# A change to a kernel

A Trainium2 kernel in raw Bass. Each change is traced through the code before it is run; then its result is given, and at the end why.

## The inputs

From the reference program:

~~~python
D_MODEL = 2048
BATCH = 1
SEQ = 1024
DEPTH = 1
FOX_HEADS = 8
FOX_HEAD_DIM = 128
FOX_WIDTH = FOX_HEADS * FOX_HEAD_DIM
SWA_Q_HEADS = 16
SWA_KV_HEADS = 4
SWA_HEAD_DIM = 64
SWA_GROUP = SWA_Q_HEADS // SWA_KV_HEADS
SWA_WIDTH = SWA_Q_HEADS * SWA_HEAD_DIM
SWA_KV_WIDTH = SWA_KV_HEADS * SWA_HEAD_DIM
WINDOW = 128
Q_BLOCK = 128
LN_EPS = 1e-5
NEG_INF = -1e30
DEEPNORM_ALPHA = (2.0 * DEPTH) ** 0.25
DEEPNORM_BETA = (8.0 * DEPTH) ** -0.25
_SPLIT_SIZES = (FOX_WIDTH, FOX_WIDTH, FOX_WIDTH, FOX_HEADS,
                SWA_WIDTH, SWA_KV_WIDTH, SWA_KV_WIDTH,
                FOX_WIDTH, SWA_WIDTH,
                D_MODEL, D_MODEL)
IN_WIDTH = sum(_SPLIT_SIZES)
SPLIT_IDX = tuple(int(v) for v in np.cumsum(_SPLIT_SIZES)[:-1])
kernel_name = "hybrid_fox_swa_gated_deepnorm_adaln"
_drawn_inputs = setup_inputs
def setup_inputs(seed: int = 0) -> dict:
    key = jax.random.key(seed)
    ks = jax.random.split(key, 13)
    f32 = jnp.float32
    nrm = lambda k, shape, s: jax.random.normal(k, shape, f32) * s
    x = nrm(ks[0], (BATCH, SEQ, D_MODEL), 1.0)
    c = nrm(ks[1], (BATCH, D_MODEL), 1.0)
    w_ada = nrm(ks[2], (DEPTH, D_MODEL, 3 * D_MODEL), 0.5 * D_MODEL ** -0.5)
    b_ada = nrm(ks[3], (DEPTH, 3 * D_MODEL), 0.02)
    w_in = nrm(ks[4], (DEPTH, D_MODEL, IN_WIDTH), D_MODEL ** -0.5)
    b_f = jnp.linspace(2.0, 7.0, FOX_HEADS, dtype=f32)[None, :] + nrm(ks[5], (DEPTH, FOX_HEADS), 0.1)
    attn_sinks = nrm(ks[6], (DEPTH, SWA_Q_HEADS), 1.0)
    w_br_fox = nrm(ks[7], (DEPTH, FOX_WIDTH, D_MODEL), DEEPNORM_BETA * FOX_WIDTH ** -0.5)
    w_br_swa = nrm(ks[8], (DEPTH, SWA_WIDTH, D_MODEL), DEEPNORM_BETA * SWA_WIDTH ** -0.5)
    w_out = nrm(ks[9], (DEPTH, D_MODEL, D_MODEL), DEEPNORM_BETA * D_MODEL ** -0.5)
    ln_g = 1.0 + nrm(ks[10], (DEPTH, D_MODEL), 0.02)
    ln_b = nrm(ks[11], (DEPTH, D_MODEL), 0.02)
    return {"x": x, "c": c, "w_ada": w_ada, "b_ada": b_ada, "w_in": w_in, "b_f": b_f,
            "attn_sinks": attn_sinks, "w_br_fox": w_br_fox, "w_br_swa": w_br_swa,
            "w_out": w_out, "ln_g": ln_g, "ln_b": ln_b}
def setup_inputs(seed=0):
    import zlib
    import numpy as np
    out = dict(_drawn_inputs(seed))
    spreads = {}
    factors = {'b_ada': 8.0, 'b_f': 29.96, 'attn_sinks': 24.304, 'ln_g': 8.201, 'ln_b': 8.327}
    for name, (base, spread) in spreads.items():
        noise = np.random.default_rng([zlib.crc32(name.encode()), seed]).standard_normal(out[name].shape)
        drawn = base * np.exp(spread * noise) if base else spread * noise
        out[name] = __import__('jax').numpy.asarray(drawn.astype(out[name].dtype))
    for name, factor in factors.items():
        out[name] = (out[name] * factor).astype(out[name].dtype)
    return out
~~~

## The kernel

This version passes the check below. Parts that the changes do not touch are left out, as marked.

~~~python
from contextlib import ExitStack
import concourse.bass as bass
from concourse import mybir
F32 = mybir.dt.float32
F32R = mybir.dt.float32r
ALU = mybir.AluOpType
ACT = mybir.ActivationFunctionType
AX = mybir.AxisListType
ds = bass.ds
P = 128
D = 2048
SEQ = 1024
HALF = 512
KD = D // P
FOX_HEADS = 8
FOX_WIDTH = 1024
SWA_HEADS = 16
SWA_KV = 4
SWA_D = 64
# ... lines 20 to 25 left out
COL_REST = COL_FLOG + FOX_HEADS
# ... lines 27 to 29 left out
B_FQ = B_SV + SWA_KV * SWA_D // P
B_FK = B_FQ + FOX_WIDTH // P
B_FV = B_FK + FOX_WIDTH // P
B_G = B_FV + FOX_WIDTH // P
B_M = B_G + (FOX_WIDTH + SWA_WIDTH) // P
BLOCKS = B_M + 2 * D // P
# ... lines 36 to 41 left out
class Steps:
    def __init__(self, eng, sem):
        self.eng, self.sem, self.total, self.base, self.n = eng, sem, 0, 0, 0
    def enter(self, before=0):
        self.base, self.n = self.total + before, 0
# ... lines 47 to 49 left out
    def __call__(self, ins):
        self.n += 1
        ins.then_inc(self.sem, 1)
        self.eng.wait_ge(self.sem, self.base + self.n)
def build(nc, x, c, w_ada, b_ada, w_in, b_f, attn_sinks, w_br_fox, w_br_swa, w_out, ln_g, ln_b, out):
# ... lines 55 to 61 left out
    proj_d = nc.dram_tensor("proj_scratch", (BLOCKS, P, SEQ), F32).ap()
    o_d = nc.dram_tensor("o_scratch", (KD, P, SEQ), F32).ap()
    gate_d = nc.dram_tensor("gate_scratch", (1, D), F32).ap()
    q_heads = proj_d[B_SQ:B_SK].rearrange("b (e d) t -> d (b e) t", d=SWA_D)
    k_heads = proj_d[B_SK:B_SV].rearrange("b (e d) t -> d (b e) t", d=SWA_D)
    o_heads = o_d[FOX_HEADS:KD].rearrange("b (e d) t -> d (b e) t", d=SWA_D)
    ctx = ExitStack()
    with ctx:
# ... lines 70 to 73 left out
        def sb(name, shape, dt=F32, scope=ctx):
            return scope.enter_context(nc.sbuf_tensor(name, shape, dt))
# ... lines 76 to 84 left out
        def load_chunk(sp, n, slot, source, first=False):
            if not first:
                sp.wait_ge(chunk_lo, n - 1)
            dst = w_raw[:, slot, :].rearrange("p (k n) -> p k n", k=source.shape[1])
            sp.dma_start(dst, source).then_inc(chunk_loaded[slot], 16)
        def split_hi(act, n, slot, loads):
# ... lines 91 to 93 left out
            nc.scalar.copy(w_hi[:, slot, :], w_raw[:, slot, :]).then_inc(chunk_hi, 1)
        def split_lo(dve, n, slot):
            dve.wait_ge(chunk_hi, n + 1)
            nc.vector.tensor_tensor(w_lo[:, slot, :], w_raw[:, slot, :], w_hi[:, slot, :].bitcast(F32),
                                    ALU.subtract).then_inc(chunk_lo, 1)
        def load_og(sp, q):
            n0, n1 = OG_GROUPS[q]
            k0 = OG_ORDER[n0]
            for half, (src, base) in enumerate(((proj_d, B_G), (o_d, 0))):
                sp.dma_start(go_in[:, n0:n1, half, :],
                             src[base + k0:base + k0 + n1 - n0, :, 0:HALF].rearrange("k p t -> p k t")
                             ).then_inc(og_in[q], 16)
        main = ExitStack()
        with main:
            psums = ExitStack()
            main.enter_context(psums)
            def pst(name, shape):
                return psums.enter_context(nc.psum_tensor(name, shape, F32))
            projP = pst("projP", [P, 2, HALF])
# ... lines 113 to 118 stand in the diff
            h_hi = sb("h_hi", [P, KD, SEQ], F32R, main)
            with ExitStack() as before_h_lo:
                xnT = sb("xnT", [P, KD, SEQ], F32, before_h_lo)
            with ExitStack() as after_h_lo:
                go_in = sb("go_in", [P, KD, 2, HALF], F32, after_h_lo)
            h_lo = sb("h_lo", [P, KD, SEQ], F32R, main)
            stage = sb("stage", [P, 2, HALF], F32, main)
            ident = sb("ident", [P, P], F32, main)
# ... lines 127 to 133 stand in the diff
            row_sum = sb("row_sum", [P, 4], F32, main)
            row_inv = sb("row_inv", [P, 4], F32, main)
            sink_exp = sb("sink_exp", [P, 4], F32, main)
# ... lines 137 to 146 left out
            with ExitStack() as s1:
                gate_raw = sb("gate_raw", [P, D], F32, s1)
                gate_acc = sb("gate_acc", [P, D], F32, s1)
                fg = [sb(f"fg{i}", [FOX_HEADS, SEQ], F32, s1) for i in range(5)]
                bf_c = sb("bf_c", [FOX_HEADS, 1], F32, s1)
# ... lines 152 to 161 left out
                s_bias = sb("s_bias", [P, 2, 4, 2, P], F32, s2)
# ... lines 163 to 167 left out
                spT_hi = sb("spT_hi", [P, 2, 4 * P], F32R, s2)
                spT_lo = sb("spT_lo", [P, 2, 4 * P], F32R, s2)
                so_st = sb("so_st", [SWA_D, 2, HALF], F32, s2)
# ... lines 171 to 177 stand in the diff
                fk_lo = sb("fk_lo", [P, SEQ], F32R, s3)
                fv_hi = sb("fv_hi", [P, 8, P], F32R, s3)
# ... lines 180 to 187 stand in the diff
            x_var = sem("x_var")
            x_std = sem("x_std")
            x_turned = sem("x_turned")
# ... lines 191 to 223 left out
            cum_hi = sem("cum_hi")
            cum_ready = sem("cum_ready")
# ... lines 226 to 232 left out
            s_biased = sem("s_biased")
# ... lines 234 to 243 left out
            s_stored = sem("s_stored")
            f_q_loaded = [sem("f_q_loaded_0"), sem("f_q_loaded_1")]
            f_kv_loaded = sem("f_kv_loaded")
            f_k_hi = sem("f_k_hi")
            f_k = sem("f_k")
# ... lines 249 to 252 left out
            f_q = sem("f_q")
# ... lines 254 to 258 left out
            f_turned = sem("f_turned")
            f_pt_hi = sem("f_pt_hi")
            f_pt = sem("f_pt")
            f_pv = sem("f_pv")
            f_half = sem("f_half")
            f_o = sem("f_o")
            f_stored = sem("f_stored")
            block = main.enter_context(nc.Block())
# ... lines 267 to 269 left out
            def _(sp):
# ... lines 271 to 304 left out
                sp.dma_start(fg[0][:], proj_d[0, 0:FOX_HEADS, :]).then_inc(fg_loaded, 16)
# ... lines 306 to 320 left out
                with sp.Fori(0, 2) as g:
                    with sp.Fori(0, 4) as m:
                        for par in range(2):
                            u = 8 * g + 2 * m + par
                            block_in(u + B_G, COL_REST + P * (u + (B_FQ - 1)))
# ... lines 326 to 332 stand in the diff
                                             ).then_inc(s_loaded[par], 16)
                                sp.dma_start(sk_raw[r], k_heads[:, ds(2 * g, 2), ds(t0, P)]
                                             ).then_inc(s_loaded[par], 16)
                            sp.dma_start(sv_raw[:, par, :], proj_d[ds(g + B_SV, 1), :, ds(t0, P)]
                                         .rearrange("a p t -> p (a t)")).then_inc(s_loaded[par], 16)
                sp.sem_inc(f_q, 2)
                for s in range(2):
                    sp.wait_ge(proj_stored[s], 16 * B_G)
                with sp.Fori(0, FOX_HEADS) as h:
                    for i in range(8):
                        if i % 2 == 0:
                            block_in(4 * h + (B_M + i // 2), 4 * P * h + (col_rest(B_M) + P * (i // 2)))
                        if i == 0:
                            sp.wait_ge(s_v, 16)
# ... lines 347 to 354 stand in the diff
                                     .rearrange("a p t -> p (a t)")).then_inc(f_q_loaded[i % 2], 16)
                load_chunk(sp, TAIL, 0, wbs_v[:, :, 0:P])
                sp.wait_ge(chunk_used, TAIL - 1)
                sp.wait_ge(s_stored, 256 + 1)
# ... lines 359 to 361 left out
                load_og(sp, 2)
            @block.gpsimd
# ... lines 364 to 377 stand in the diff
                own(nc.gpsimd.memset(gate_raw[:, 0:P], 0.0))
                own(nc.gpsimd.affine_select(out=gate_raw[:, 0:P], in_=gate_raw[:, 0:P], compare_op=ALU.is_ge,
                                            fill=NEG, base=0, pattern=[[-1, P]], channel_multiplier=1))
# ... lines 381 to 394 stand in the diff
                own(nc.gpsimd.memset(no_prev[:, 0:1], NEG))
                pool.dma_start(sinks[:], attn_sinks.broadcast_to([P, SWA_HEADS])).then_inc(small_loaded, 16)
                own(nc.gpsimd.iota(dist[:], pattern=[[-P, 2], [-1, P]], base=P, channel_multiplier=1,
                                   allow_small_or_imprecise_dtypes=True))
                own(nc.gpsimd.affine_select(out=dist[:, 1, :], in_=dist[:, 1, :], compare_op=ALU.is_ge, fill=FAR,
                                            base=0, pattern=[[-1, P]], channel_multiplier=1))
                nc.gpsimd.affine_select(out=dist[:, 0, :], in_=dist[:, 0, :], compare_op=ALU.is_gt, fill=FAR,
                                        base=0, pattern=[[1, P]], channel_multiplier=-1).then_inc(consts, 1)
                with pool.Fori(0, 32) as s:
                    pool.wait_ge(s_inv, s + 1)
                    for i in range(2):
                        w = sp_w[:, i].rearrange("p k t -> p (k t)")
                        last = nc.gpsimd.tensor_tensor(w, w, row_inv[:, i:i + 1].broadcast_to([P, 2 * P]), ALU.mult)
                    last.then_inc(s_norm, 1)
                with pool.Fori(0, FOX_HEADS) as h:
                    for i in range(8):
                        pool.wait_ge(f_inv, 8 * h + (i + 1))
                        w = fp_w[:, 0:i + 1].rearrange("p j t -> p (j t)")
                        nc.gpsimd.tensor_tensor(w, w, row_inv[:, 0:1].broadcast_to([P, (i + 1) * P]),
                                                ALU.mult).then_inc(f_norm, 1)
            @block.scalar
            def _(act):
                def ada_row_out(j, slot, first=False):
# ... lines 418 to 420 left out
                    nc.scalar.copy(ada_row[:, slot, :], (adaP if slot else oP)[0:1, 0:2 * P]
                                   ).then_inc(ada_row_ready, 1)
                def x_step(t, slot, first=False):
# ... lines 424 to 426 left out
                    for q in range(4):
                        act.wait_ge(x_turned, 4 * t + (q + 1))
                        nc.scalar.copy(xnT[:, 4 * q:4 * q + 4, ds(t * P, P)],
                                       (sP if q < 2 else tP)[:, q % 2, :].rearrange("p (j t) -> p j t", j=4)
                                       ).then_inc(xt_copied, 1)
                def modulate(j):
# ... lines 433 to 438 left out
                    nc.scalar.copy(h_hi[:, ds(j, 1), :], xnT[:, ds(j, 1), :]).then_inc(h_hi_ready, 1)
# ... lines 440 to 458 left out
                def copy_proj(b, half):
# ... lines 460 to 465 left out
                    nc.scalar.copy(stage[:, half, :], projP[:, half, :]).then_inc(proj_copied, 1)
                    act.wait_ge(proj_copied, 2 * b + (half + 1))
                    dst = proj_d[ds(b, 1), :, half * HALF:(half + 1) * HALF].rearrange("a p t -> p (a t)")
                    act.dma_start(dst, stage[:, half, :]).then_inc(proj_stored[half], 16)
# ... lines 470 to 479 left out
                nc.scalar.activation(fg[2][:], fg[1][:], ACT.Exp).then_inc(fg_exp, 1)
                with act.Fori(B_FQ, B_FQ + KD) as b:
# ... lines 482 to 488 stand in the diff
                with act.Fori(B_FQ + KD + 1, B_G) as b:
                    proj_step(b)
                def high_parts(slot, loads, u):
# ... lines 492 to 494 left out
                    nc.scalar.copy(sk_hi[:, slot], sk_raw[:]).then_inc(s_hi, 1)
                def unit(g, m, par, last=False):
# ... lines 497 to 499 left out
                    nc.scalar.copy(sv[:, par, :, 0, :], tP[:, 0, 0:P].rearrange("p (e d) -> p e d", e=2)
                                   ).then_inc(s_vt_hi, 1)
                    for e in range(2):
# ... lines 503 to 511 left out
                        for k in range(2):
                            act.wait_ge(s_turned, 2 * s + (k + 1))
                            nc.scalar.copy(spT_hi[:, k, :], tP[:, k, :]).then_inc(s_pt_hi, 1)
# ... lines 515 to 518 left out
                    act.wait_ge(s_stored, 16 * u + 1)
                    for e in range(2):
                        nc.scalar.copy(so_st[:, e, :], (oP, adaP)[e][SWA_D:P, :]).then_inc(s_half, 1)
                    act.wait_ge(s_o, 2 * u + 3)
                    act.dma_start(o_heads[:, ds(8 * g, 8), ds((2 * m + par) * P, P)],
                                  so_st[:].rearrange("d e (i t) -> d (e i) t", i=4)).then_inc(s_stored, 16)
# ... lines 525 to 532 left out
                with act.Fori(0, FOX_HEADS) as h:
                    def q_high(i):
                        act.wait_ge(f_q_loaded[i % 2], 64 * h + 16 * (i // 2 + 1))
                        act.wait_ge(f_qk, 8 * h + i + 1)
                        nc.scalar.activation(fq_hi[:], fq_raw[:, i % 2, :], ACT.Copy,
# ... lines 538 to 544 stand in the diff
                                              tP[:, k, :].rearrange("p (j t) -> p j t", j=4))
                    last.then_inc(f_vt_hi, 1)
                    turned = 0
                    for i in range(8):
# ... lines 549 to 552 left out
                        nc.scalar.activation(fp_w[:, 0:i + 1, :].rearrange("p j t -> p (j t)"),
                                             sP[:, :, :].rearrange("p a t -> p (a t)")[:, 0:(i + 1) * P], ACT.Exp,
                                             bias=neg_max[:, 0:1], accum_out=row_sum[:, 0:1]).then_inc(f_exp, 1)
                        if e == 1:
                            copy_proj(b, 0)
# ... lines 558 to 577 stand in the diff
                nc.vector.memset(c_sb[:, KD:KD + 1], 1.0).then_inc(c_one, 1)
                dve.wait_ge(ada_b_turned, 1)
                nc.vector.tensor_copy(ada_b[:, 0, :], projP[:, 0, 0:KD])
                nc.vector.tensor_scalar(ada_b[:, 1, :], projP[:, 0, KD:2 * KD], 1.0, None, ALU.add
                                        ).then_inc(ada_b_ready, 1)
                dve.wait_ge(ada_b_ready, 1)
                def ada_sum(slot, loads):
# ... lines 585 to 588 left out
                    for k in range(1, ADA_DVE):
                        ins = nc.vector.scalar_tensor_tensor(out=a, in0=w[:, k, :], scalar=c_sb[:, k:k + 1], in1=a,
                                                             op0=ALU.mult, op1=ALU.add)
# ... lines 592 to 594 left out
                def ada_take(j, slot, bank=projP):
                    dve.wait_ge(ada_turned, j + 1)
                    nc.vector.tensor_tensor(ada_s[:, ds(j, 1), :].rearrange("p a s -> p (a s)"),
                                            bank[:, slot, 0:2],
                                            ada_b[:, :, ds(j, 1)].rearrange("p s a -> p (s a)"),
                                            ALU.add).then_inc(ada_read, 1)
                def x_step(t, slot, loads, first=False):
# ... lines 602 to 608 left out
                    nc.vector.tensor_scalar(sm[:, 0:1], mv[:, 1:2], LN_EPS, None, ALU.add).then_inc(x_var, 1)
# ... lines 610 to 618 left out
                    own(nc.vector.tensor_scalar(sm[:, 3:4], sm[:, 3:4], -0.5, 1.5, ALU.mult, ALU.add))
                    own(nc.vector.tensor_tensor(sm[:, 3:4], sm[:, 3:4], sm[:, 2:3], ALU.mult))
                    nc.vector.tensor_scalar(x_t[:, slot, :], x_t[:, slot, :], mv[:, 0:1], sm[:, 3:4],
                                            ALU.subtract, ALU.mult).then_inc(x_normed, 1)
                    dve.wait_ge(x_normed, t + 1)
                def h_low(j):
                    dve.wait_ge(h_hi_ready, j + 1)
                    nc.vector.tensor_tensor(h_lo[:, ds(j, 1), :], xnT[:, ds(j, 1), :],
                                            h_hi[:, ds(j, 1), :].bitcast(F32), ALU.subtract).then_inc(h_ready, 1)
# ... lines 628 to 672 left out
                z, a, e, t, acc = [f[:] for f in fg]
                dve.wait_ge(fg_loaded, 32)
                dve.wait_ge(consts, 1)
                def gate_step(k):
                    proj_step(k + B_FQ)
                    dve.wait_ge(gate_loaded, 16 * (k + 1))
                    nc.vector.scalar_tensor_tensor(out=gate_acc[:], in0=gate_raw[:], scalar=c_sb[:, ds(k, 1)],
                                                   in1=gate_acc[:], op0=ALU.mult, op1=ALU.add).then_inc(gate_added, 1)
                    dve.wait_ge(gate_added, k + 2)
                own.enter()
                own(nc.vector.tensor_scalar(z, z, bf_c[:, 0:1], None, ALU.add))
# ... lines 684 to 690 left out
                own(nc.vector.tensor_scalar(t, e, 2.0, None, ALU.add))
# ... lines 692 to 697 left out
                own(nc.vector.tensor_scalar(acc, t, 1.0 / 15.0, None, ALU.mult))
                own.leave(3)
                gate_step(2)
                def series(n):
                    own(nc.vector.scalar_tensor_tensor(out=acc, in0=acc, scalar=1.0 / (2 * n + 1), in1=t,
                                                       op0=ALU.add, op1=ALU.mult))
# ... lines 704 to 710 left out
                own(nc.vector.scalar_tensor_tensor(out=acc, in0=acc, scalar=1.0, in1=a, op0=ALU.add, op1=ALU.mult))
                own(nc.vector.scalar_tensor_tensor(out=a, in0=acc, scalar=-2.0, in1=z, op0=ALU.mult, op1=ALU.add))
                own(nc.vector.memset(t, 1.0))
                own.leave(3)
                gate_step(6)
                nc.vector.tensor_tensor_scan(acc, t, a, 0.0, ALU.mult, ALU.add).then_inc(cum_done, 1)
# ... lines 717 to 728 stand in the diff
                for q in range(4):
                    last = nc.vector.tensor_tensor(gate_row[:, q * HALF:(q + 1) * HALF],
                                                   (sP if q < 2 else tP)[0:1, q % 2, :],
                                                   gate_row[:, q * HALF:(q + 1) * HALF], ALU.add)
# ... lines 733 to 744 left out
                def low_parts(slot, u):
                    dve.wait_ge(s_hi, u + 1)
                    top = slice(SWA_D, P)
                    nc.vector.scalar_tensor_tensor(out=sq[top], in0=sq_raw[top], scalar=SWA_D ** -0.5,
                                                   in1=sq[top].bitcast(F32), op0=ALU.mult, op1=ALU.subtract
                                                   ).then_inc(s_prep, 1)
                    low = slice(0, SWA_D)
                    nc.vector.tensor_tensor(sk_lo[:, slot], sk_raw[low], sk_hi[low, slot].bitcast(F32),
                                            ALU.subtract).then_inc(s_prep, 1)
                def unit(g, m, par, last=False):
# ... lines 755 to 757 left out
                    nc.vector.tensor_tensor(sv[:, par, :, 1, :], tP[:, 0, 0:P].rearrange("p (e d) -> p e d", e=2),
                                            sv[:, par, :, 0, :].bitcast(F32), ALU.subtract).then_inc(s_v, 1)
                    for e in range(2):
# ... lines 761 to 763 left out
                        for k in range(2):
                            now = k == par
                            if par == 0 and not now:
                                ins = nc.vector.scalar_tensor_tensor(
                                    out=sp_w[:, :, k, :], in0=sc[:, :, k, :], scalar=no_prev[:, ds(m, 1)],
                                    in1=s_bias[:, e, :, 0, :], op0=ALU.add, op1=ALU.add)
                            else:
                                ins = nc.vector.tensor_tensor(sp_w[:, :, k, :], sc[:, :, k, :],
                                                              s_bias[:, e, :, 1 if now else 0, :], ALU.add)
# ... lines 773 to 778 left out
                        nc.vector.tensor_tensor(sink_exp[:], neg_max[:], sinks[:, ds(8 * g + 4 * e, 4)],
                                                ALU.add).then_inc(s_max, 1)
                        split_lo(dve, 2 * b + (e + 1), 1 - e)
                        dve.wait_ge(s_exp, s + 1)
                        own(nc.vector.tensor_tensor(row_inv[:], row_sum[:], sink_exp[:], ALU.add))
                        nc.vector.reciprocal(row_inv[:], row_inv[:]).then_inc(s_inv, 1)
                        dve.wait_ge(s_inv, s + 1)
                        for i in range(2, 4):
                            w = sp_w[:, i].rearrange("p k t -> p (k t)")
                            ins = nc.vector.tensor_tensor(w, w, row_inv[:, i:i + 1].broadcast_to([P, 2 * P]),
                                                           ALU.mult)
                        ins.then_inc(s_norm, 1)
                        for k in range(2):
                            dve.wait_ge(s_pt_hi, 2 * s + (k + 1))
                            nc.vector.tensor_tensor(spT_lo[:, k, :], tP[:, k, :], spT_hi[:, k, :].bitcast(F32),
                                                    ALU.subtract).then_inc(s_pt, 1)
                    if not last:
                        low_parts(1 - par, u + 1)
                    for e in range(2):
                        dve.wait_ge(s_half, 2 * u + (e + 1))
                        nc.vector.tensor_tensor(so_st[:, e, :], (oP, adaP)[e][0:SWA_D, :], so_st[:, e, :], ALU.add
# ... lines 800 to 813 left out
                unit(1, 3, 0)
                unit(1, 3, 1, last=True)
                own.leave(12)
# ... lines 817 to 829 stand in the diff
                            fv_lo[:, 4 * k:4 * k + 4, :].rearrange("p j t -> p (j t)"), tP[:, k, :],
                            fv_hi[:, 4 * k:4 * k + 4, :].bitcast(F32).rearrange("p j t -> p (j t)"), ALU.subtract)
                    last.then_inc(f_v, 1)
                    turned = 0
                    for i in range(8):
# ... lines 835 to 843 left out
                        for k in range(i // 4 + 1):
                            turned += 1
# ... lines 846 to 858 stand in the diff
                    return nc.tensor.transpose(dst, src, ident[:])
                pe.wait_ge(ident_ready, 1)
# ... lines 861 to 878 left out
                def ada_chunk(j, slot, loads, first=False):
                    row = (adaP if slot else oP)[0:1, 0:2 * P]
# ... lines 881 to 958 left out
                with pe.Fori(0, 2) as g:
                    with pe.Fori(0, 4) as m:
                        for par in range(2):
                            u = 8 * g + 2 * m + par
                            b = u + B_G
                            def scores(e):
# ... lines 965 to 967 left out
                                for i in range(4):
                                    dst = sP[:, i // 2, 2 * P * (i % 2):2 * P * (i % 2 + 1)]
                                    nc.tensor.matmul(dst, sq[:, 4 * e + i, :], sk_hi[:, :, e, :],
                                                     start=True, stop=False)
                                    last = nc.tensor.matmul(dst, sq[0:SWA_D, 4 * e + i, :], sk_lo[:, :, e, :],
# ... lines 973 to 982 left out
                            def weigh(e):
# ... lines 984 to 986 left out
                                out_e = (oP, adaP)[e]
# ... lines 988 to 1009 left out
                with pe.Fori(0, FOX_HEADS) as h:
                    pe.wait_ge(f_kv_loaded, 32 * h + 32)
                    pe.wait_ge(s_pt, 64 + 1)
                    pe.wait_ge(f_pt, 12 * h + 1)
                    for j in range(8):
                        last = turn(tP[:, j // 4, (j % 4) * P:(j % 4 + 1) * P], fv_raw[:, j * P:(j + 1) * P])
                    last.then_inc(f_vt, 1)
                    turned = 0
                    for i in range(8):
# ... lines 1019 to 1022 left out
                        pe.wait_ge(f_q, 8 * h + (i + 3))
                        if i == 0:
                            pe.wait_ge(f_k, h + 2)
                            pe.wait_ge(s_biased, 32 + 1)
                        pe.wait_ge(f_exp, 8 * h + i + 1)
                        for a in range(i // 4 + 1):
                            c0, c1 = a * HALF, min((a + 1) * HALF, (i + 1) * P)
                            dst = sP[:, a, 0:c1 - c0]
                            nc.tensor.matmul(dst, fcq[:], cum_k[:, c0:c1], start=True, stop=False)
# ... lines 1032 to 1034 left out
                            for part, (q, k) in enumerate(((fq_hi, fk_hi), (fq_hi, fk_lo), (fq_lo, fk_hi))):
                                last = nc.tensor.matmul(dst, q[:], k[:, c0:c1], start=False, stop=(part == 2))
# ... lines 1037 to 1041 left out
                        for j in range(i + 1):
                            last = turn(tP[:, j // 4, (j % 4) * P:(j % 4 + 1) * P], fp_w[:, j, :])
                            if j == 3 or j == i:
# ... lines 1045 to 1058 stand in the diff
            yP = last_part.enter_context(nc.psum_tensor("yP", [P, 4, HALF], F32))
            zP = last_part.enter_context(nc.psum_tensor("zP", [P, 4, HALF], F32))
            with ExitStack() as late:
# ... lines 1062 to 1110 left out
            @block.sync
            def _(sp):
                def aux_in(nb, H):
# ... lines 1114 to 1120 stand in the diff
                for s in range(2):
                    sp.wait_ge(proj_stored[s], 16 * BLOCKS)
                aux_in(0, 0)
# ... lines 1124 to 1126 left out
                for H in range(2):
# ... lines 1128 to 1134 left out
                    with sp.Fori(0, 4) as cg:
                        for kk in range(8):
# ... lines 1137 to 1142 left out
                            if kk == 5 and H == 1:
                                sp.wait_ge(chunk_used, TAIL + 96)
                                for src, dst in ((ln_g, lng_all), (ln_b, lnb_all)):
                                    sp.dma_start(dst[:, ds(cg * HALF, HALF)],
                                                 src[0:1, ds(cg * HALF, HALF)].broadcast_to([P, HALF])
                                                 ).then_inc(ln_all_loaded, 16)
                            if kk == 3:
                                sp.wait_ge(z_read, 4 * cg + (16 * H + 4))
                                sp.dma_start(gate_sl[:], gate_d[0:1, ds(cg * HALF, HALF)].broadcast_to([P, HALF])
                                             ).then_inc(gate_slice_loaded, 16)
                            if H == 0 and kk % 2 == 0:
# ... lines 1154 to 1156 left out
                                for w, src, base in ((0, o_d, 0), (1, proj_d, B_G)):
                                    sp.dma_start(aux[:, w, :], src[ds(k + base, 1), :, HALF:SEQ]
# ... lines 1159 to 1165 left out
            def _(pool):
# ... lines 1167 to 1171 left out
                for cs in range(4):
# ... lines 1173 to 1175 left out
                    pool.dma_start(lng[:], ln_g[0:1, cols].broadcast_to([P, HALF])).then_inc(ln_loaded, 16)
                    pool.dma_start(lnb[:], ln_b[0:1, cols].broadcast_to([P, HALF])).then_inc(ln_loaded, 16)
                    for tb in range(4):
                        nc.gpsimd.tensor_scalar(z[:, tb, cols], z[:, tb, cols], z_mv[:, tb, 0:1],
                                                z_sm[:, 3, tb:tb + 1], ALU.subtract, ALU.mult
# ... lines 1181 to 1186 left out
                    for tb in range(4):
                        pool.wait_ge(pool_step_2, 8 * cs + 5 + tb)
                        nc.gpsimd.tensor_tensor(z[:, tb, cols], z[:, tb, cols], lnb[:], ALU.add
# ... lines 1190 to 1193 left out
                for tb in range(4):
# ... lines 1195 to 1199 left out
                    nc.gpsimd.tensor_tensor(z[:, tb, cols], z[:, tb, cols], lnb_all[:, cols], ALU.add
# ... lines 1201 to 1203 left out
            def _(act):
# ... lines 1205 to 1209 left out
                def og_high(n):
                    k = OG_ORDER[n]
                    act.wait_ge(og_t, n + 1)
                    nc.scalar.copy(og_hi[:, k, :], go_in[:, n, 1, :]).then_inc(og_hi_ready, 1)
# ... lines 1214 to 1216 left out
                def merged_high(nb, H):
                    act.wait_ge(t_ready, nb + (KD * H + 1))
                    nc.scalar.copy(mg_hi[:, ds(nb, 1), :].rearrange("p a t -> p (a t)"), ta
# ... lines 1220 to 1244 left out
                for H in range(2):
# ... lines 1246 to 1258 left out
                    def out_step(cg, last):
                        for kk in range(8):
                            c = 8 * cg + (TAIL + 64 * H + 32 + kk)
                            if H == 0 and kk % 2 == 0:
# ... lines 1263 to 1266 left out
                                nc.scalar.copy(og_hi[:, ds(k, 1), :].rearrange("p a t -> p (a t)"), aux[:, 0, :]
# ... lines 1268 to 1281 left out
            def _(dve):
                own = Steps(dve, dve_step_2)
                def og_low(n):
                    k = OG_ORDER[n]
                    dve.wait_ge(og_hi_ready, n + 1)
                    nc.vector.tensor_tensor(og_lo[:, k, :], go_in[:, n, 1, :], og_hi[:, k, :].bitcast(F32),
                                            ALU.subtract).then_inc(og_ready, 1)
# ... lines 1289 to 1296 left out
                def merge(nb, H):
                    dve.wait_ge(y_read, 2 * nb + (2 * KD * H + 2))
                    nc.vector.tensor_tensor(ta, ta, tb_, ALU.add).then_inc(t_ready, 1)
# ... lines 1300 to 1302 left out
                    nc.vector.tensor_tensor(mg_lo[:, ds(nb, 1), :].rearrange("p a t -> p (a t)"), ta,
                                            mg_hi[:, ds(nb, 1), :].bitcast(F32).rearrange("p a t -> p (a t)"),
                                            ALU.subtract).then_inc(mg_ready, 1)
# ... lines 1306 to 1334 left out
                def norm_scalars(H):
# ... lines 1336 to 1339 left out
                    nc.vector.tensor_scalar(z_sm[:, 0, :], z_mv[:, :, 1], LN_EPS, None, ALU.add).then_inc(z_var, 1)
# ... lines 1341 to 1345 left out
                    own(nc.vector.tensor_scalar(w, w, -0.5, 1.5, ALU.mult, ALU.add))
# ... lines 1347 to 1349 left out
                for H in range(2):
# ... lines 1351 to 1368 left out
                    def out_step(cg, last=False):
                        for kk in range(8):
# ... lines 1371 to 1373 left out
                            if H == 0 and kk % 2 == 0:
# ... lines 1375 to 1380 left out
                                nc.vector.tensor_tensor(
                                    og_lo[:, ds(k, 1), :].rearrange("p a t -> p (a t)"), aux[:, 0, :],
                                    og_hi[:, ds(k, 1), :].bitcast(F32).rearrange("p a t -> p (a t)"),
                                    ALU.subtract).then_inc(og_ready, 1)
# ... lines 1385 to 1389 left out
                        for tb in range(4):
# ... lines 1391 to 1397 left out
                            nc.vector.scalar_tensor_tensor(out=z[:, tb, cols], in0=z[:, tb, cols], scalar=ALPHA,
                                                           in1=z_tmp[:, tb, :], op0=ALU.mult, op1=ALU.add
# ... lines 1400 to 1415 left out
                for tb in range(4):
                    nc.vector.scalar_tensor_tensor(out=z[:, tb, cols], in0=z[:, tb, cols], scalar=z_mv[:, tb, 0:1],
                                                   in1=lng_all[:, cols], op0=ALU.subtract, op1=ALU.mult
                                                   ).then_inc(ln_part, 1)
                    dve.wait_ge(ln_part, tb + 1)
                    nc.vector.scalar_tensor_tensor(out=z[:, tb, cols], in0=z[:, tb, cols],
                                                   scalar=z_sm[:, 3, tb:tb + 1], in1=lnb_all[:, cols],
                                                   op0=ALU.mult, op1=ALU.add).then_inc(dve_out, 1)
# ... lines 1424 to 1491 left out
~~~

## The check

Each version is built for the chip and then run in the instruction-level simulator with its race detector on. The run must end, and the outputs must be finite and agree with the reference within bounds. A version can fail by a data race, a semaphore race, a deadlock, NaN or inf, wrong values, a read of memory that it has not written, or a refusal by the build. The simulator fills memory that was never written with NaN and refuses most reads of bytes that still belong to an earlier tile.

## Change 1, to the kernel above

~~~diff
--- before.py
+++ after.py
@@ -113,6 +113,7 @@
             sP = pst("sP", [P, 2, HALF])
             tP = pst("tP", [P, 2, HALF])
             oP = pst("oP", [P, HALF])
+            oP4 = oP[:].rearrange("p (u w t) -> p u w t", u=2, w=2)
             adaP = pst("adaP", [P, HALF])
             with ExitStack() as x_scope:
                 x_t = sb("x_t", [P, 2, D], F32, x_scope)
@@ -127,7 +128,6 @@
             ident_r = sb("ident_r", [P, P], F32R, main)
             mask_r = sb("mask_r", [P, P], F32R, main)
             cum_k = sb("cum_k", [P, SEQ], F32R, main)
-            cum_q = sb("cum_q", [P, SEQ], F32R, main)
             head_sel = sb("head_sel", [P, FOX_HEADS], F32, main)
             c_sb = sb("c_sb", [P, KD + 1], F32, main)
             neg_max = sb("neg_max", [P, 4], F32, main)
@@ -171,7 +171,6 @@
             with ExitStack() as s3:
                 fq_raw = sb("fq_raw", [P, 2, P], F32, s3)
                 fv_raw = sb("fv_raw", [P, SEQ], F32, s3)
-                fk_raw = sb("fk_raw", [P, SEQ], F32, s3)
                 fq_hi = sb("fq_hi", [P, P], F32R, s3)
                 fq_lo = sb("fq_lo", [P, P], F32R, s3)
                 fk_hi = sb("fk_hi", [P, SEQ], F32R, s3)
@@ -180,8 +179,9 @@
                 fv_lo = sb("fv_lo", [P, 8, P], F32R, s3)
                 fcq = sb("fcq", [P, P], F32R, s3)
                 fp_w = sb("fp_w", [P, 8, P], F32, s3)
-                fpT = sb("fpT", [P, 8, 2, P], F32R, s3)
-                fo_st = sb("fo_st", [P, P], F32, s3)
+                fk_raw = fp_w[:].rearrange("p j t -> p (j t)")
+                fpT = sb("fpT", [P, 8, 2, 2, P], F32R, s3)
+                fo_st = sb("fo_st", [P, 2, P], F32, s3)
             og_in = [sem(f"og_in_{q}") for q in range(len(OG_GROUPS))]
             x_loaded = [sem("x_loaded_0"), sem("x_loaded_1")]
             x_normed = sem("x_normed")
@@ -326,7 +326,7 @@
                             sp.wait_ge(s_prep, 2 * u + 1)
                             if par == 0:
                                 sp.wait_ge(gate_stored, 16)
-                                sp.wait_ge(cum_ready, 2)
+                                sp.wait_ge(cum_ready, 1)
                             t0 = (2 * m + par) * P
                             for r in (slice(0, SWA_D), slice(SWA_D, P)):
                                 sp.dma_start(sq_raw[r], q_heads[:, ds(8 * g, 8), ds(t0, P)]
@@ -347,8 +347,9 @@
                             sp.wait_ge(s_qk, 32 + 1)
                             sp.wait_ge(f_k, h + 1)
                             sp.wait_ge(f_vt, h + 1)
-                            for base, dst in ((B_FK, fk_raw), (B_FV, fv_raw)):
-                                sp.dma_start(dst[:], proj_d[ds(h + base, 1), :, :]
+                            sp.wait_ge(f_turned, 12 * h + 1)
+                            for base, dst in ((B_FK, fk_raw), (B_FV, fv_raw[:])):
+                                sp.dma_start(dst, proj_d[ds(h + base, 1), :, :]
                                              .rearrange("a p t -> p (a t)")).then_inc(f_kv_loaded, 16)
                         sp.wait_ge(f_q, 8 * h + (i + 1))
                         sp.dma_start(fq_raw[:, i % 2, :], proj_d[ds(h + B_FQ, 1), :, i * P:(i + 1) * P]
@@ -364,14 +365,14 @@
             def _(pool):
                 own = Steps(pool, pool_step)
                 for signal in (gate_added, s_prep, s_qk, s_biased, s_pt, s_o, s_stored, f_k, f_vt, f_qk, f_exp, f_pt, f_o,
-                               f_stored):
+                               f_stored, f_turned):
                     pool.sem_inc(signal, 1)
                 own.enter()
                 own(nc.gpsimd.memset(ident[:], 0.0))
                 nc.gpsimd.affine_select(out=ident[:], in_=ident[:], compare_op=ALU.not_equal, fill=1.0, base=0,
                                         pattern=[[-1, P]], channel_multiplier=1).then_inc(ident_ready, 1)
                 own(nc.gpsimd.memset(head_sel[:], 0.0))
-                for q in range(4):
+                for q in range(2):
                     own(nc.gpsimd.affine_select(out=head_sel[:], in_=head_sel[:], compare_op=ALU.not_equal, fill=1.0,
                                                 base=-32 * q, pattern=[[-1, FOX_HEADS]], channel_multiplier=1))
                 pool.wait_ge(h_ready, KD)
@@ -381,14 +382,11 @@
                 own(nc.gpsimd.tensor_copy(mask_r[:], gate_raw[:, 0:P]))
                 pool.wait_ge(ident_ready, 1)
                 own(nc.gpsimd.tensor_copy(ident_r[:], ident[:]))
-                for t in (cum_k, cum_q):
-                    own(nc.gpsimd.memset(t[:].bitcast(F32), 0.0))
-                for t, q in ((cum_q, 0), (cum_q, 32), (cum_k, 64), (cum_k, 96)):
-                    own(nc.gpsimd.memset(t[q:q + FOX_HEADS, :].bitcast(F32), 1.0))
+                own(nc.gpsimd.memset(cum_k[:].bitcast(F32), 0.0))
                 own(nc.gpsimd.memset(ones[:], 1.0))
                 nc.gpsimd.memset(gate_acc[:], 0.0).then_inc(consts, 1)
                 pool.wait_ge(gate_stored, 16)
-                pool.wait_ge(cum_ready, 2)
+                pool.wait_ge(cum_ready, 1)
                 for t in (sv, sk_hi, sk_lo):
                     own(nc.gpsimd.memset(t[:].bitcast(F32), 0.0))
                 own(nc.gpsimd.memset(no_prev[:], 0.0))
@@ -482,7 +480,6 @@
                     proj_step(b)
                 act.wait_ge(cum_done, 1)
                 nc.scalar.activation(cum_k[0:FOX_HEADS, :], fg[4][:], ACT.Copy, scale=-1.0).then_inc(cum_hi, 1)
-                nc.scalar.copy(cum_q[64:64 + FOX_HEADS, :], fg[4][:]).then_inc(cum_hi, 1)
                 proj_step(B_FQ + KD)
                 act.wait_ge(gate_ready, 1)
                 act.dma_start(gate_d, gate_row).then_inc(gate_stored, 16)
@@ -538,7 +535,7 @@
                                              scale=float(P) ** -0.5).then_inc(f_q_hi, 1)
                     q_high(0)
                     act.wait_ge(f_kv_loaded, 32 * h + 32)
-                    nc.scalar.copy(fk_hi[:], fk_raw[:]).then_inc(f_k_hi, 1)
+                    nc.scalar.copy(fk_hi[:], fk_raw).then_inc(f_k_hi, 1)
                     act.wait_ge(f_vt, h + 2)
                     for k in range(2):
                         last = nc.scalar.copy(fv_hi[:, 4 * k:4 * k + 4, :],
@@ -558,20 +555,21 @@
                         for k in range(i // 4 + 1):
                             turned += 1
                             n = min(4, i + 1 - 4 * k)
-                            act.wait_ge(f_turned, 12 * h + turned)
-                            nc.scalar.copy(fpT[:, 4 * k:4 * k + n, 0, :],
+                            act.wait_ge(f_turned, 12 * h + turned + 1)
+                            nc.scalar.copy(fpT[:, 4 * k:4 * k + n, e, 0, :],
                                            tP[:, k, 0:n * P].rearrange("p (j t) -> p j t", j=n)).then_inc(f_pt_hi, 1)
                         if i < 7:
                             q_high(i + 1)
                         if e == 1:
                             copy_proj(b, 1)
-                        act.wait_ge(f_pv, 8 * h + (i + 1))
-                        act.wait_ge(s_stored, 256 + 1)
-                        act.wait_ge(f_stored, 128 * h + 16 * i + 1)
-                        nc.scalar.copy(fo_st[:], oP[:, 0:P]).then_inc(f_half, 1)
-                        act.wait_ge(f_o, 8 * h + (i + 2))
-                        act.dma_start(o_d[ds(h, 1), :, i * P:(i + 1) * P].rearrange("a p t -> p (a t)"),
-                                      fo_st[:]).then_inc(f_stored, 16)
+                        if e == 1:
+                            act.wait_ge(f_pv, 4 * h + (i // 2 + 1))
+                            act.wait_ge(s_stored, 256 + 1)
+                            act.wait_ge(f_stored, 64 * h + 16 * (i // 2) + 1)
+                            nc.scalar.copy(fo_st[:], oP4[:, :, 0, :]).then_inc(f_half, 1)
+                            act.wait_ge(f_o, 4 * h + (i // 2 + 2))
+                            act.dma_start(o_d[ds(h, 1), :, (i - 1) * P:(i + 1) * P].rearrange("a p t -> p (a t)"),
+                                          fo_st[:].rearrange("p u t -> p (u t)")).then_inc(f_stored, 16)
             @block.vector
             def _(dve):
                 own = Steps(dve, dve_step)
@@ -717,12 +715,10 @@
                 with dve.Fori(7, KD) as k:
                     gate_step(k)
                 dve.wait_ge(cum_done, 1)
-                dve.wait_ge(cum_hi, 2)
+                dve.wait_ge(cum_hi, 1)
                 nc.vector.scalar_tensor_tensor(out=cum_k[32:32 + FOX_HEADS, :], in0=acc, scalar=-1.0,
                                                in1=cum_k[0:FOX_HEADS, :].bitcast(F32), op0=ALU.mult,
                                                op1=ALU.subtract).then_inc(cum_ready, 1)
-                nc.vector.tensor_tensor(cum_q[96:96 + FOX_HEADS, :], cum_k[0:FOX_HEADS, :].bitcast(F32), acc,
-                                        ALU.add).then_inc(cum_ready, 1)
                 proj_step(B_FQ + KD)
                 dve.wait_ge(gate_loaded, 16 * (KD + 1))
                 dve.wait_ge(gate_summed, 1)
@@ -817,13 +813,15 @@
                 with dve.Fori(0, FOX_HEADS) as h:
                     def q_low(i):
                         dve.wait_ge(f_q_hi, 8 * h + (i + 1))
-                        nc.vector.scalar_tensor_tensor(out=fq_lo[:], in0=fq_raw[:, i % 2, :], scalar=float(P) ** -0.5,
-                                                       in1=fq_hi[:].bitcast(F32), op0=ALU.mult, op1=ALU.subtract)
-                        nc.vector.tensor_scalar(fcq[:], cum_q[:, i * P:(i + 1) * P].bitcast(F32),
-                                                head_sel[:, ds(h, 1)], None, ALU.mult).then_inc(f_q, 1)
+                        low = nc.vector.scalar_tensor_tensor(out=fq_lo[:], in0=fq_raw[:, i % 2, :],
+                                                             scalar=float(P) ** -0.5, in1=fq_hi[:].bitcast(F32),
+                                                             op0=ALU.mult, op1=ALU.subtract)
+                        if i == 0:
+                            low = nc.vector.tensor_copy(fcq[:], head_sel[:, ds(h, 1)].broadcast_to([P, P]))
+                        low.then_inc(f_q, 1)
                     q_low(0)
                     dve.wait_ge(f_k_hi, h + 1)
-                    nc.vector.tensor_tensor(fk_lo[:], fk_raw[:], fk_hi[:].bitcast(F32), ALU.subtract).then_inc(f_k, 1)
+                    nc.vector.tensor_tensor(fk_lo[:], fk_raw, fk_hi[:].bitcast(F32), ALU.subtract).then_inc(f_k, 1)
                     dve.wait_ge(f_vt_hi, h + 1)
                     for k in range(2):
                         last = nc.vector.tensor_tensor(
@@ -846,13 +844,14 @@
                             n = min(4, i + 1 - 4 * k)
                             dve.wait_ge(f_pt_hi, 12 * h + turned)
                             nc.vector.tensor_tensor(
-                                fpT[:, 4 * k:4 * k + n, 1, :],
+                                fpT[:, 4 * k:4 * k + n, e, 1, :],
                                 tP[:, k, 0:n * P].rearrange("p (j t) -> p j t", j=n),
-                                fpT[:, 4 * k:4 * k + n, 0, :].bitcast(F32), ALU.subtract).then_inc(f_pt, 1)
+                                fpT[:, 4 * k:4 * k + n, e, 0, :].bitcast(F32), ALU.subtract).then_inc(f_pt, 1)
                         if i < 7:
                             q_low(i + 1)
-                        dve.wait_ge(f_half, 8 * h + (i + 1))
-                        nc.vector.tensor_tensor(fo_st[:], oP[:, P:2 * P], fo_st[:], ALU.add).then_inc(f_o, 1)
+                        if e == 1:
+                            dve.wait_ge(f_half, 4 * h + (i // 2 + 1))
+                            nc.vector.tensor_tensor(fo_st[:], oP4[:, :, 1, :], fo_st[:], ALU.add).then_inc(f_o, 1)
             @block.tensor
             def _(pe):
                 def turn(dst, src):
@@ -1045,14 +1044,16 @@
                                 last.then_inc(f_turned, 1)
                         turned += i // 4 + 1
                         proj(b, e, 36, MMS)
-                        pe.wait_ge(f_pt, 12 * h + turned + 1)
-                        pe.wait_ge(f_o, 8 * h + i + 1)
-                        for j in range(i + 1):
-                            nc.tensor.matmul(oP[:, 0:2 * P], fv_hi[:, j, :], fpT[:, j, :, :],
-                                             start=(j == 0), stop=False)
-                            last = nc.tensor.matmul(oP[:, 0:P], fv_lo[:, j, :], fpT[:, j, 0, :],
-                                                    start=False, stop=(j == i))
-                        last.then_inc(f_pv, 1)
+                        if e == 1:
+                            pe.wait_ge(f_pt, 12 * h + turned + 1)
+                            pe.wait_ge(f_o, 4 * h + (i // 2 + 1))
+                            for j in range(i + 1):
+                                u0 = 1 if j == i else 0
+                                nc.tensor.matmul(oP4[:, u0:2, :, :], fv_hi[:, j, :], fpT[:, j, u0:2, :, :],
+                                                 start=(j == 0), stop=False)
+                                last = nc.tensor.matmul(oP4[:, u0:2, 0, :], fv_lo[:, j, :], fpT[:, j, u0:2, 0, :],
+                                                        start=False, stop=(j == i))
+                            last.then_inc(f_pv, 1)
         with ExitStack() as last_part:
             def sb2(name, shape, dt=F32):
                 return sb(name, shape, dt, last_part)
@@ -1114,7 +1115,7 @@
                     for w in range(2):
                         sp.dma_start(aux[:, w, :], proj_d[ds(nb + (B_M + KD * w), 1), :, H * HALF:(H + 1) * HALF]
                                      .rearrange("a p t -> p (a t)")).then_inc(aux_loaded, 16)
-                sp.wait_ge(f_stored, 1024 + 1)
+                sp.wait_ge(f_stored, 512 + 1)
                 load_og(sp, 3)
                 load_chunk(sp, TAIL + 2, 0, wbf_v[:, :, 0:P])
                 load_og(sp, 4)
~~~

### Trace

1. Hunks in order:
- `oP4` is a view of the `oP` bank as [P, 2, 2, 128].
- `cum_q` goes.
- `fk_raw` becomes a view of `fp_w`. `fpT` gains a pair axis, and `fo_st` becomes [P, 2, P].
- `cum_ready` waits go from 2 to 1.
- SP waits for `f_turned` at 12h+1, and `f_turned` gets an initial +1.
- `head_sel` is filled at row groups 0 and 32 only. The `cum_k` rows of ones go.
- `cum_hi` drops to one increment.
- ACT, DVE and PE do PV, `f_half`, `f_o` and `f_stored` once per pair of i.
- `fcq` is copied from `head_sel` at i=0.
- The tail waits for `f_stored` 513.

2. Does dropping the query term change the values? Scores were q·k + cum[query] − cum[key]. The removed term is constant along keys, and `neg_max` and `row_sum` are per query row, so softmax cancels it. `head_sel` is 1 at p = h and p = 32+h. `cum_k[0:8]` is −cum rounded, and `cum_k[32:40]` is −cum minus that, which is the low part. The other rows are zero in both operands. The values hold.

3. `fcq` overwrite: head h writes it in `q_low(0)` after `f_q_hi` 8h+1. ACT gives that after `act.wait_ge(f_qk, 8 * h + i + 1)`, which with the initial +1 means 8h score groups are finished. Its last reader is done. `head_sel` is complete before `consts`, which DVE has waited for. `f_q` still rises once per i, and PE's i=0 wait of 8h+3 equals 2 + 8h + 1. Closed.

4. `cum_ready`: one increment, from the `cum_k[32:40]` instruction, and the printed waits ask for 1. `cum_hi` has one increment and a wait of 1. The DVE instruction reads `acc` and follows ACT's read through `cum_hi`, so the `fg` tiles of S1 are free afterwards. Waits in left-out lines cannot be judged.

5. PV by pairs. At i=1: j=0 has u0=0 and writes all 512 columns (one 2 KiB bank) with start, then the low part into w=0. j=1 has u0=1 and writes only u=1. At i=7: j=0..6 cover both queries, j=7 only u=1. Causality is right, since i−1 has blocks 0..i−1, written into e=0. A single start per bank avoids the cleared-bits hazard that the Trainium skill's PSUM page describes. 512 columns is the permitted maximum.

6. Counts: `f_pv` reaches 4 per head and ACT waits 4h+1..4h+4. `f_half` is the same. `f_o` starts at 1; PE waits 4h+1 for the first pair and ACT 4h+2. `f_stored` rises 64 per head, with first wait 1 and final value 513. They agree.

7. Even i loses PE's `f_pt` wait. Can the transposes of i+1 overwrite `tP` while DVE still reads it for i? The PE wait before those transposes is in left-out lines. They consume `fp_w` normalised by Pool, which waits `f_inv` 8h+(i+2). DVE issues that after its `fpT` subtraction of i, and its queue is strict FIFO. ACT's copy precedes that subtraction through `f_pt_hi`. The data chain closes it provided PE waits for the norm, as the data requires.

8. `fpT` reuse: i=2 rewrites e=0 after ACT at i=1 waited `f_pv`; DVE's half follows `f_pt_hi`. Ordered.

9. `fk_raw` in `fp_w`, steady state. Head h's DMA follows `f_turned` 12h+1, with 12 turns per head (4·1 + 4·2), so the last readers of `fp_w` are finished. The exp of i=0 overwrites it after scores that waited `f_k` h+2, so both reads of `fk_raw` are done. Could SP's new wait hang? Before it SP issues `block_in` for the next block and has issued `fq_raw` for i=7, so the turns of i=7 do not appear to depend on anything behind the wait. `block_in`'s body is left out.

10. First head. S2 and S3 are successive scopes, so they share addresses if allocation is stack-like, which Pool's waits before filling `sv` and `sk_hi` also indicate for S1 and S2. At h=0 the DMA into `fk_raw` is guarded by `s_v` 16, `s_qk` 32 + 1, `f_k` 1, `f_vt` 1 and `f_turned` 1. The last three are met by the initial increments. `s_qk` 33 means only that the score matmuls of s=31 are finished.

11. What lies under the new address? The old `fk_raw` was at S3 offset 5 to 9 KiB, after `fq_raw` (1 KiB) and `fv_raw` (4 KiB). That fits raw loads and `sq`, which `s_qk` protects. The new S3 offsets are:
- `fq_hi` 5, `fq_lo` 5.5, `fk_hi` 6, `fk_lo` 10, `fv_hi` 14, `fv_lo` 18, `fcq` 22;
- `fp_w` 22.5 to 26.5 KiB.

12. S2 from the shapes in use: `sq_raw` 4, `sk_raw` 1, `sv_raw` 1, `sq` 4, `sk_hi` 2, `sk_lo` 2, `sv` 2, `dist` 1, `s_bias` 8 and `sp_w` 4 KiB make about 29 KiB ahead of `spT_hi`, if all the unprinted ones stand there. Buffers dead at `s_qk` 33 are the raws, `sq`, `sk_hi` and `sk_lo` (14 KiB) and perhaps `dist`. With `s_bias` after the small buffers it ends near 25 KiB and `sp_w` follows; with some of them behind `s_bias`, a final `sp_w` is still at 25 to 29. Both overlap 22.5 to 26.5. The exact order is in left-out lines.

13. Is the live use ordered with the DMA? After the matmuls of s=31 DVE adds `s_bias[:, e, ...]` into `sp_w`, ACT takes exp, Pool and DVE multiply by `row_inv`, and PE turns `sp_w`. None of these precedes `s_qk` 33. `s_v` 16 comes at the start of that unit's DVE work. `block_in` before the waits asks at most for chunk splits of the unit's e=0 half. Nothing printed orders SP's write after these accesses. Formerly `fp_w` was first written by ACT's exp, long after them.

14. Space: `cum_q` returns 4 KiB; S3 goes from about 39 to 43.5 KiB beside an S2 of about 41. Growth is absent or tiny.

15. The arithmetic, pair counts and steady-state reuse hold. The fault met first would be at h=0: SP's key load into `fp_w` bytes against the last window unit's use of `s_bias` or `sp_w`. Only the unprinted S2 order could clear it. A data race is the forecast.

Verdict before the run: it fails with a data race (chance of passing: 30 in 100).

### Result

The version failed with a data race.

~~~text
RaceCondition: Single-core race (core 0)
WRITE(fp_w) without proper synchronization with prior op READ(s_bias) which is DVE instruction #812, but this WRITE is only synchronized with DVE instructions through #808. The current op is SDMA packets on HWDGE queue of SP (qSPDynamicHW) engines 0,1,2,3,4,5,6,7,8,9,10,11,12,13,14,15 (#281 on engine 0).
Prior Instruction I-3263 : DVE TensorTensor out=[dt.float32@sp_w_set+128:[[1024, 128], [256, 4], [1, 128]]] in=[dt.float32@sP_set+128:[[1024, 128], [256, 4], [1, 128]], dt.float32@s_bias_set+1152:[[2048, 128], [256, 4], [1, 128]]] op=AluOpType.add  update:S[s_biased]++1
Current Instruction I-480 :  SP DMACopy out=[dt.float32@fp_w_set:[[1024, 128], [1, 1024]], R64[SP_bcreg0_lo:SP_bcreg0_hi]] in=[dt.float32@proj_scratch_set:R[SP_tmp_478][[1024, 128], [1, 1024]], R64[SP_bcreg0_lo:SP_bcreg0_hi]] queue=qSPDynamicHW mode=Copy oob_is_err=True cce_op=AluOpType.bypass single_packet=False ant_dge_precooked=True  update:S[f_kv_loaded]+=16
~~~

## Trying a fix

Steps 13 and 15 found it: the `fp_w` write is SP's h=0 `fk_raw` load; DVE #812 reads `s_bias` for `sp_w` in the last unit, beyond #808. `s_o` 33, ACT's own wait for u=15, also follows the exp, turns and weighting.

~~~diff
--- before.py
+++ after.py
@@ -349,4 +349,5 @@
                             sp.wait_ge(f_vt, h + 1)
                             sp.wait_ge(f_turned, 12 * h + 1)
+                            sp.wait_ge(s_o, 32 + 1)
                             for base, dst in ((B_FK, fk_raw), (B_FV, fv_raw[:])):
                                 sp.dma_start(dst, proj_d[ds(h + base, 1), :, :]
~~~

The initial one and two increments in each of 16 units make `s_o` 33, after every use of `s_bias` and `sp_w`. The last unit seems to need only chunks that `block_in` issues before the wait, so a deadlock is unlikely, though that body is unprinted. The larger `fpT` may reach `so_st`, but ACT waits for `s_stored` 257 at i=1, and only j=0 and 1 are written before that. A pass is likely. Chance of passing: 80 in 100.

The patched version passed the check.

The run confirms that waiting for `s_o` at 33 removes the race without a deadlock; the patched version was not run on a chip. It cures the fault but adds more order than needed: `s_pt` at 65 already follows the bias reads and the `sp_w` turns, and `fv_raw` and the later query loads are held too. A wait for `s_pt` at 65 was not run. "in the last unit", the second `s_o` increment and the weighting order rest partly on left-out lines.

## Why change 1 failed

The deciding rule is the detector's: a write must be ordered after earlier accesses to its bytes, whichever tile's name they then had. Of the waits printed in front of the load at h=0, `f_k`, `f_vt` and `f_turned` were met by initial increments, `s_v` 16 comes before the last unit's bias reads, and `s_qk` 33 stops at the score matmuls.

Before the change, DVE wrote the S3 offsets now under `fp_w` as `fv_lo` and `fcq`, by the printed shapes. `fp_w` itself was first written by ACT's exp, behind PE's `s_biased` 32 + 1 wait, which does not gate SP.

A chip can be harmed, since the Trainium skill's architecture page calls unsynchronised access to the same memory a real hazard; not run.

The trace in hindsight. The cause was reached. Steps 10 to 13 decided it and hold. The recount agrees on 12 turns per head, `f_stored` 513 and S3 at 39 to 43.5 KiB; the S2 total of about 41 KiB and the end of `s_bias` near 25 KiB stay estimates.

Steps 10 and 12 rested on the unprinted scope opening and S2 order, step 13 on the unprinted `block_in`, and step 7 on an unprinted PE wait. The message settles that `fp_w` overlaps `s_bias` and that no wait covers the read. The patched version keeps the dropped query term, the pairwise PV, the counts and the new place of `fp_w`, and it passes, so those doubts close for this check.

To carry over. When a buffer filled by DMA becomes a view of a compute buffer in a scope that reuses an earlier scope's bytes, recompute its offset and, for the first trip, check that the waits its issuing engine has made, directly or through other engines, cover the last accesses to the earlier tenants there.
